# A change to a kernel

A Trainium2 kernel in Tile. Each change is traced through the code before it is run; then its result is given, and at the end why.

## The inputs

From the reference program:

~~~python
D_MODEL = 2048
BATCH = 1
SEQ = 256
DEPTH = 1
DN_HEAD_DIM = 128
DN_HEADS = (D_MODEL // 2) // DN_HEAD_DIM
DN_WIDTH = DN_HEADS * DN_HEAD_DIM
CONV_WIDTH = 4
CHUNK = 64
POOL_WINDOWS = (2, 4, 8, 16)
POOL_GROUPS = len(POOL_WINDOWS)
POOL_WIDTH = D_MODEL - DN_WIDTH
POOL_GROUP_DIM = POOL_WIDTH // POOL_GROUPS
MIX_WIDTH = DN_WIDTH + POOL_WIDTH
IN_COLS = 4 * DN_WIDTH + 2 * DN_HEADS + POOL_WIDTH
N_EXPERTS = 16
N_GROUPS = 4
EXPERTS_PER_GROUP = N_EXPERTS // N_GROUPS
TOP_K = 2
D_EXPERT = 1024
DISPATCH_BLOCK = 128
PLE_DIM = 256
ALPHA = (2.0 * DEPTH) ** 0.25
BETA_INIT = (8.0 * DEPTH) ** -0.25
LN_EPS = 1e-5
RMS_EPS = 1e-6
kernel_name = "hybrid_deltanet_pool_groupmoe_deepnorm"
_drawn_inputs = setup_inputs
def setup_inputs(seed: int = 0) -> dict:
    key = jax.random.key(seed)
    ks = jax.random.split(key, 24)
    f32 = jnp.float32
    nrm = lambda k, shape: jax.random.normal(k, shape, f32)
    dt = jnp.exp(jax.random.uniform(ks[5], (DEPTH, DN_HEADS), f32, math.log(1e-3), math.log(1e-1)))
    return {
        "x": nrm(ks[0], (BATCH, SEQ, D_MODEL)),
        "p": nrm(ks[1], (DEPTH, BATCH, SEQ, PLE_DIM)),
        "w_in": nrm(ks[2], (DEPTH, D_MODEL, IN_COLS)) * D_MODEL ** -0.5,
        "conv_w": nrm(ks[3], (DEPTH, CONV_WIDTH, 3 * DN_WIDTH)) * CONV_WIDTH ** -0.5,
        "a_log": jnp.log(jax.random.uniform(ks[4], (DEPTH, DN_HEADS), f32, 1.0, 16.0)),
        "dt_bias": dt + jnp.log(-jnp.expm1(-dt)),
        "dn_norm_w": 1.0 + 0.02 * nrm(ks[6], (DEPTH, DN_HEAD_DIM)),
        "pool_w": nrm(ks[7], (DEPTH, POOL_GROUPS, POOL_GROUP_DIM, POOL_GROUP_DIM)) * POOL_GROUP_DIM ** -0.5,
        "pool_scale": 1.0 + 0.1 * nrm(ks[8], (DEPTH, POOL_WIDTH)),
        "w_out": nrm(ks[9], (DEPTH, MIX_WIDTH, D_MODEL)) * (MIX_WIDTH ** -0.5 * BETA_INIT),
        "ln1_g": 1.0 + 0.02 * nrm(ks[10], (DEPTH, D_MODEL)),
        "ln1_b": 0.02 * nrm(ks[11], (DEPTH, D_MODEL)),
        "w_router": nrm(ks[12], (D_MODEL, N_EXPERTS)) * D_MODEL ** -0.5,
        "b_router": 0.01 * nrm(ks[13], (N_EXPERTS,)),
        "w_e_gate": nrm(ks[14], (DEPTH, N_EXPERTS, D_MODEL, D_EXPERT)) * D_MODEL ** -0.5,
        "w_e_up": nrm(ks[15], (DEPTH, N_EXPERTS, D_MODEL, D_EXPERT)) * D_MODEL ** -0.5,
        "w_e_down": nrm(ks[16], (DEPTH, N_EXPERTS, D_EXPERT, D_MODEL)) * (D_EXPERT ** -0.5 * BETA_INIT),
        "ln2_g": 1.0 + 0.02 * nrm(ks[17], (DEPTH, D_MODEL)),
        "ln2_b": 0.02 * nrm(ks[18], (DEPTH, D_MODEL)),
        "w_ple_proj": nrm(ks[19], (DEPTH, PLE_DIM, D_MODEL)) * (PLE_DIM ** -0.5 * BETA_INIT),
        "w_ple_gate": nrm(ks[20], (DEPTH, D_MODEL, D_MODEL)) * D_MODEL ** -0.5,
    }
def setup_inputs(seed=0):
    import zlib
    import numpy as np
    out = dict(_drawn_inputs(seed))
    spreads = {}
    factors = {'dn_norm_w': 3.555, 'ln2_g': 2.948, 'ln2_b': 2.963}
    for name, (base, spread) in spreads.items():
        noise = np.random.default_rng([zlib.crc32(name.encode()), seed]).standard_normal(out[name].shape)
        drawn = base * np.exp(spread * noise) if base else spread * noise
        out[name] = __import__('jax').numpy.asarray(drawn.astype(out[name].dtype))
    for name, factor in factors.items():
        out[name] = (out[name] * factor).astype(out[name].dtype)
    return out
~~~

## The kernel

This version passes the check below. Parts that the changes do not touch are left out, as marked.

~~~python
import math
from collections import deque
from itertools import chain
from contextlib import ExitStack
import concourse.bass as bass
import concourse.tile as tile
from concourse import mybir
from concourse.bass import ds
F32 = mybir.dt.float32
F32R = mybir.dt.float32r
I32 = mybir.dt.int32
AF = mybir.ActivationFunctionType
# ... lines 13 to 15 left out
D = 2048
S = 256
NB = S // 128
NE = 16
DE = 1024
PLE = 256
SL = 64
FAR = 4096.0
KC = D // 128
# ... lines 25 to 31 stand in the diff
DA, DS, DU, DT, DV, DW, DR, DN = (6, 8), (12, 10), (3, 3), (4, 4), (6, 2), (3, 3), (4, 4), (14, 8)
DH = 128
NH = 8
CONV = 4
ALPHA = 2.0 ** 0.25
LN_EPS = 1e-5
RMS_EPS = 1e-6
def trunk(tc, x, p, w_in, conv_w, a_log, dt_bias, dn_norm_w, pool_w, pool_scale, w_out,
          ln1_g, ln1_b, w_router, b_router, w_e_gate, w_e_up, w_e_down, ln2_g, ln2_b,
# ... lines 41 to 43 left out
    with es:
        es.enter_context(tc.manual_schedule())
        const = es.enter_context(tc.tile_pool(name="const", bufs=1, side="left"))
        rawH = es.enter_context(tc.tile_pool(name="rawH", bufs=4, side="left"))
# ... lines 48 to 50 left out
        ident = const.tile([128, 128], F32, name="ident")
# ... lines 52 to 57 left out
        nc.gpsimd.affine_select(ident, ones, pattern=[[-1, 128]], base=0, channel_multiplier=1,
# ... lines 59 to 76 left out
        mhalf = const.tile([128, 1], F32, name="mhalf")
# ... lines 78 to 80 left out
        slot = const.tile([128, SL], F32, name="slot")
        nc.gpsimd.iota(slot, pattern=[[1, SL]], base=0, channel_multiplier=0, allow_small_or_imprecise_dtypes=True)
        tri4 = const.tile([128, 4, 4], F32, name="tri4")
# ... lines 84 to 88 left out
        def rsqrt(dst, src):
# ... lines 90 to 92 left out
            nc.gpsimd.tensor_tensor(dst, src, mhalf.to_broadcast([128, n]), op=ALU.pow)
        hlH = head.enter_context(tc.tile_pool(name="hlH", bufs=8, side="left"))
        ypool = head.enter_context(tc.tile_pool(name="ypool", bufs=1, side="left"))
        yh = ypool.tile([128, KC, S], F32R, name="yh")
        yl = ypool.tile([128, KC, S], F32R, name="yl")
# ... lines 98 to 101 left out
        pp = post.enter_context(tc.tile_pool(name="pp", bufs=4, space=PSUM))
        pd = mix.enter_context(tc.tile_pool(name="pd", bufs=4, space=PSUM))
        xh = dn.tile([128, KC, S], F32R, name="xh")
        xl = dn.tile([128, KC, S], F32R, name="xl")
# ... lines 106 to 113 left out
        xs = [[t1k("x0"), t1k("x1")] for t in range(NB)]
# ... lines 115 to 213 left out
        def delta(hg, st):
# ... lines 215 to 315 left out
            for n, b in enumerate(LEVELS):
# ... lines 317 to 331 left out
                pt = psd("pt").rearrange("p (u c) -> p u c", c=64)
# ... lines 333 to 419 left out
            for hp in range(2):
# ... lines 421 to 426 left out
                yy = y[:, 2 * hp:2 * hp + 2]
# ... lines 428 to 468 left out
        bg = deque([gates()])
        evs, pools = deque(), deque()
        def step():
            for q in (evs, pools, bg):
                while q:
                    try:
                        next(q[0])
                        break
                    except StopIteration:
                        q.popleft()
        def conv(kind, hg, h0, ps):
            hp = (h0, h0 + 1)
            cb = {h: {"q": 0, "k": 8, "v": 16}[kind] + 4 * hg + h for h in hp}
            acc = {h: t256("acc") for h in hp}
# ... lines 483 to 530 left out
                w = rawH.tile([128, 4, 256], F32, name="raw", tag="raw")
# ... lines 532 to 539 left out
        raws = deque([lambda: rawH.tile([128, 2, 512], F32, name="raw", tag="raw")])
        def stream(srcs):
            for s in srcs:
                raws.rotate(1)
                raw = raws[0]()
                nc.sync.dma_start(raw, s.rearrange("(k p) c -> p k c", p=128))
                hi = hlH.tile([128, 2, 512], F32R, name="hi", tag="hl")
                lo = hlH.tile([128, 2, 512], F32R, name="lo", tag="hl")
                for k in range(2):
                    nc.scalar.copy(hi[:, k], raw[:, k])
                    nc.vector.tensor_sub(lo[:, k], raw[:, k], hi[:, k])
                    yield (hi, lo)
        def win_srcs():
            for kind, hg in order:
                c = base[kind] + 512 * hg
                for k in range(0, KC, 2):
                    yield w_in[k * 128:(k + 2) * 128, c:c + 512]
        def wout_srcs():
            for cs, ks in wout_order:
                for c in cs:
                    for k in ks:
                        yield w_out[k * 128:(k + 2) * 128, c * 512:(c + 1) * 512]
        wout_order = [((0, 1), (8, 10, 12, 14, 0, 2)), ((0, 1), (4, 6)), ((2,), range(0, KC, 2)), ((3,), range(0, KC, 2))]
        ws = stream(chain(win_srcs(), wout_srcs()))
        ready = deque()
        for n in range(LOOK):
            xload(n)
            xpose(2 * n)
            for _ in range(2):
                ready.append(next(ws))
        for gidx, (kind, hg) in enumerate(order):
            if kind == "q":
                bg.append(delta(hg, st[hg]))
            banks = [pp.tile([128, 2, 256], F32, name="pp", tag="pp") for _ in range(2)]
            for k0 in range(0, KC, 2):
                if gidx == 0:
                    if LOOK + k0 // 2 < 4:
                        xload(LOOK + k0 // 2)
                    if k0 + 2 * LOOK < KC:
                        xpose(k0 + 2 * LOOK)
                hi, lo = ready[0]
                for bk in range(2):
                    nxt = next(ws, None)
                    if nxt:
                        ready.append(nxt)
                    for h in (2 * bk, 2 * bk + 1):
                        hc = slice(h * 128, (h + 1) * 128)
                        o = banks[bk][:, h % 2]
                        for k in range(2):
                            kk = k0 + k
                            first = kk == 0 and h % 2 == 0
                            last = kk == KC - 1
                            for n, (a, b) in enumerate(((hi, xh), (hi, xl), (lo, xh))):
                                nc.tensor.matmul(o, a[:, k, hc], b[:, kk], start=(first and n == 0), stop=(last and n == 2),
                                                 skip_group_check=True)
                        if h % 2 and k0 == KC - 2:
                            evs.append(evac(kind, hg, h - 1, banks[bk]))
                        step()
                ready.popleft()
                ready.popleft()
            if gidx == 0:
                xs = None
        acc = {}
        def wout(c, ks, first, last):
            if first:
                acc[c] = [pp.tile([128, 512], F32, name="pp", tag="pp") for _ in range(NB)]
            for k0 in ks:
                hi, lo = ready[0]
                for k in range(2):
                    nxt = next(ws, None)
                    if nxt:
                        ready.append(nxt)
                    for t in range(NB):
                        ts_ = slice(t * 128, (t + 1) * 128)
                        for n, (a, b) in enumerate(((yh, hi), (yh, lo), (yl, hi))):
                            nc.tensor.matmul(acc[c][t], a[:, k0 + k, ts_], b[:, k], start=(first and k0 == ks[0] and k == 0 and n == 0),
                                             stop=(last and k0 == ks[-1] and k == 1 and n == 2))
                        step()
                ready.popleft()
                ready.popleft()
        for c in (0, 1):
            wout(c, wout_order[0][1], True, False)
# ... lines 622 to 628 stand in the diff
        spool["raw"] = rawH
# ... lines 630 to 635 stand in the diff
            return hl.tile([128, 1040], dtype, name=name, tag="hl")[:, 0:1024]
        def n16(name):
            return const.tile([128, NB, NE], F32, name=name)
        pm_ = post.enter_context(tc.tile_pool(name="pm", bufs=3, space=PSUM))
        plg = post.enter_context(tc.tile_pool(name="plg", bufs=1, space=PSUM))
        def pm():
            return pm_.tile([128, 512], F32, name="pm", tag="pm")
        rw = hl_tile("rw")
        wr, wg1, wb1 = (rw[:, n * 256:(n + 1) * 256].rearrange("p (k e) -> p k e", e=NE) for n in range(3))
        sums = rw[:, 768:800].rearrange("p (a e) -> p a e", e=NE)
        br = rw[:, 800:816]
        cols = hl_tile("cols")
        nc.scalar.dma_start(wr, w_router.rearrange("(k p) e -> p k e", p=128))
        nc.scalar.dma_start(br, b_router[None, :].to_broadcast([128, NE]))
        for n, v in enumerate((ln1_g, ln1_b, ln2_g, ln2_b)):
            nc.scalar.dma_start(cols[n * KC:(n + 1) * KC, 0:128], v.rearrange("(b c) -> b c", c=128))
        for n, v in enumerate((ln1_g, ln1_b)):
# ... lines 653 to 655 left out
        nc.gpsimd.tensor_tensor(below, le, ident, op=ALU.subtract)
        lncol = const.tile([128, 4, KC], F32, name="lncol")
        ln1p = const.tile([128, 2, 2, 8], F32, name="ln1p")
        gw, bw = (const.tile([128, NE], F32, name=n) for n in ("gw", "bw"))
        def router_weights():
# ... lines 661 to 663 left out
            nc.tensor.transpose(ps[:, 0:64], cols[0:64, 0:128], ident[0:64, 0:64])
            for j in range(2):
                nc.tensor.transpose(ps[:, 64 + j * 16:80 + j * 16], cols[0:16, 640 + j:896:2], ident[0:16, 0:16])
            yield
            nc.vector.tensor_copy(lncol.rearrange("p a k -> p (a k)"), ps[:, 0:64])
            nc.vector.tensor_copy(ln1p.rearrange("p j n q -> p (j n q)"), ps[:, 64:96])
            for n, v in enumerate((wg1, wb1)):
                nc.vector.tensor_tensor(v, wr, lncol[:, n, :, None].to_broadcast([128, KC, NE]), op=ALU.mult)
                nc.vector.tensor_reduce(sums[:, n], v.rearrange("p k e -> p e k"), axis=AX.X, op=ALU.add)
# ... lines 673 to 679 left out
            nc.vector.tensor_tensor(bw, ps[:, 16:32], br, op=ALU.add)
# ... lines 681 to 683 left out
        def rows256(w, row):
            return w[row, :].rearrange("(p j) f -> p j f", j=2)
# ... lines 686 to 689 left out
        todo = deque((("rows", w, e * D + q * 256, j), "whole") for e in range(NE) for w in (wg, wu) for q in range(8) for j in range(2))
        loaded = deque()
        def begin(tag):
            n = min(SLOTS[tag][1], len(todo))
            raw, slot_ = slot_tile(tag), [tag, n]
            new = [todo.popleft() for _ in range(n)]
            srcs = [v for v, _ in new]
            parts = [raw[:, i * 1024:(i + 1) * 1024] for i in range(n)]
            if n == 2 and srcs[0][0] == srcs[1][0] == "rows" and srcs[0][1:3] == srcs[1][1:3]:
                load(rows256(srcs[0][1], slice(srcs[0][2], srcs[0][2] + 256)), raw)
            else:
                for v, part in zip(srcs, parts):
# ... lines 702 to 708 stand in the diff
            cs = slice(c * 512, (c + 1) * 512)
            for t in range(NB):
                nc.vector.scalar_tensor_tensor(x1[:, t, cs], xr[:, t], ALPHA, acc[t], op0=ALU.mult, op1=ALU.add)
            for t in range(NB):
                nc.vector.bn_stats(stats[:, t, c], x1[:, t, cs])
            yield
            xT = hl_tile("xT").rearrange("p (t k c) -> p t k c", t=NB, c=128)
            for t in range(NB):
                ps = pm()
                for j in range(4):
                    d = c * 512 + j * 128
                    nc.tensor.transpose(ps[:, j * 128:(j + 1) * 128], x1[:, t, d:d + 128], ident)
                nc.scalar.copy(xT[:, t].rearrange("p k c -> p (k c)"), ps)
# ... lines 722 to 727 left out
        bg.append(router_weights())
        def run(gen):
            for _ in gen:
                pass
        for cs, ks in wout_order[1:]:
            for c in cs:
                xr = slot_tile("pre").rearrange("p (t c) -> p t c", t=NB)
                nc.sync.dma_start(xr, x[:, c * 512:(c + 1) * 512].rearrange("(t p) c -> p t c", p=128))
                for k0 in ks:
                    wout(c, (k0,), c > 1 and k0 == ks[0], k0 == ks[-1])
                    if (c == 2 and k0 % 4 == 2 or c == 3) and len(loaded) < 2 * RING:
# ... lines 739 to 751 stand in the diff
        def layer_stats(tag):
            mv = const.tile([128, NB, 2], F32, name="mv" + tag)
            rs = const.tile([128, NB], F32, name="rs" + tag)
            for t in range(NB):
                nc.vector.bn_aggr(mv[:, t], stats[:, t])
            nc.vector.tensor_scalar(rs, mv[:, :, 1], LN_EPS, None, op0=ALU.add)
# ... lines 758 to 760 left out
        def busy(n):
            ps = pm()
            for _ in range(n):
                nc.tensor.matmul(ps, ident, rw[:, 0:512], start=True, stop=True)
        busy(B0)
        nmr = const.tile([128, NB], F32, name="nmr")
        nc.vector.scalar_tensor_tensor(nmr, mv[:, :, 0], -1.0, rs, op0=ALU.mult, op1=ALU.mult)
        def standardise(c):
            for t in range(NB):
                v = x1[:, t, c * 512:(c + 1) * 512]
                nc.scalar.activation(v, v, AF.Identity, bias=nmr[:, t:t + 1], scale=rs[:, t:t + 1])
        standardise(0)
        pr, sel, w4, gate, M, posx = (n16(n) for n in ("pr", "sel", "w4", "gate", "M", "posx"))
        c2 = [const.tile([128, NB], F32, name=f"c2{i}") for i in range(3)]
        q4 = [cols[:, n:n + 128].rearrange("p (n i j) -> p n i j", i=4, j=4) for n in (384, 512)]
        g4 = [const.tile([128, 8], F32, name=f"g4{i}") for i in range(2)]
        bc = lambda a, n: a[:, :, None].to_broadcast([128, NB, n])
        for t in range(NB):
            nc.vector.scalar_tensor_tensor(pr[:, t], gw, mv[:, t, 0:1], pL[:, t], op0=ALU.mult, op1=ALU.subtract)
        nc.vector.tensor_scalar(c2[0], rs, -1.0, None, op0=ALU.mult)
        for t in range(NB):
            nc.vector.scalar_tensor_tensor(pr[:, t], pr[:, t], c2[0][:, t:t + 1], bw, op0=ALU.mult, op1=ALU.add)
        nc.vector.tensor_reduce(c2[0], pr, axis=AX.X, op=ALU.max)
        nc.vector.tensor_tensor(pr, pr, bc(c2[0], NE), op=ALU.subtract)
        nc.scalar.activation(pr, pr, AF.Exp)
        for c in range(1, 4):
            standardise(c)
        def ranks(dst, v, n):
            a, b = q4[0][:, 0:n], q4[1][:, 0:n]
            vj = v[:, :, None, :].to_broadcast([128, n, 4, 4])
            vi = v[:, :, :, None].to_broadcast([128, n, 4, 4])
            nc.vector.tensor_tensor(a, vj, vi, op=ALU.is_equal)
            nc.vector.tensor_tensor(b, vj, vi, op=ALU.is_gt)
            nc.vector.tensor_tensor(a, a, tri4[:, None].to_broadcast([128, n, 4, 4]), op=ALU.mult)
            nc.vector.tensor_add(a, a, b)
            nc.vector.tensor_reduce(dst, a, axis=AX.X, op=ALU.add)
        g44 = lambda a: a.rearrange("p t (g i) -> p (t g) i", i=4)
        ranks(g44(sel), g44(pr), 8)
        nc.vector.tensor_scalar(sel, sel, 1.5, None, op0=ALU.is_lt)
        nc.vector.tensor_mul(w4, pr, sel)
        nc.vector.tensor_reduce(g4[0], g44(w4), axis=AX.X, op=ALU.add)
        ranks(g4[1].rearrange("p (t g) -> p t g", g=4), g4[0].rearrange("p (t g) -> p t g", g=4), NB)
        nc.vector.tensor_scalar(g4[1], g4[1], 0.5, None, op0=ALU.is_lt)
        gb = g4[1][:, :, None].to_broadcast([128, 8, 4])
        nc.vector.tensor_tensor(g44(M), g44(sel), gb, op=ALU.mult)
        ps = pm().rearrange("p (a e) -> p a e", e=NE)
        nc.tensor.matmul(ps[:, 0], below, M[:, 0], start=True, stop=True)
        nc.tensor.matmul(ps[:, 1], all1, M[:, 0], start=True, stop=False)
        nc.tensor.matmul(ps[:, 1], below, M[:, 1], start=False, stop=True)
        nc.tensor.matmul(ps[:, 2], all1, M[:, 0], start=True, stop=False)
        nc.tensor.matmul(ps[:, 2], all1, M[:, 1], start=False, stop=True)
# ... lines 812 to 823 stand in the diff
            nc.vector.tensor_mul(w4, pr, M)
            nc.vector.tensor_reduce(c2[0], w4, axis=AX.X, op=ALU.add)
            nc.vector.reciprocal(c2[1], c2[0])
            nc.vector.tensor_tensor(gate, w4, bc(c2[1], NE), op=ALU.mult)
        nbk = const.tile([128, NE], F32, name="nbk")
        cnt = const.tile([128, NE], F32, name="cnt")
        ntot = const.tile([128, 1], F32, name="ntot")
        ntoti = const.tile([128, 1], I32, name="ntoti")
        head.close()
        keep = es.enter_context(tc.tile_pool(name="keep", bufs=1, side="left"))
        r0 = keep.tile([128, NB, D], F32, name="r0")
        evac = es.enter_context(tc.tile_pool(name="evac", bufs=6, side="right"))
        def keep_tile(name, dtype=F32):
            return keep.tile([128, 1040], dtype, name=name, tag="X", bufs=4)
        def x_tiles():
            return [keep_tile("X")[:, 0:1024].rearrange("p (k s) -> p k s", s=128) for _ in range(2)]
# ... lines 840 to 845 stand in the diff
            eng.tensor_tensor(lo, raw, hi, op=ALU.subtract)
            return hi, lo
        def onehot(q):
            P = keep.tile([128, NB, 2, SL], F32, name="P", tag="P", bufs=2)
            for t in range(NB):
                nc.vector.tensor_tensor(P[:, t], slot[:, None, :].to_broadcast([128, 2, SL]),
                                        posx[:, t, 2 * q:2 * q + 2, None].to_broadcast([128, 2, SL]), op=ALU.is_equal)
            return P
        P0 = onehot(0)
# ... lines 855 to 857 left out
        psum = es.enter_context(tc.tile_pool(name="psum", bufs=4, space=PSUM))
        def pa():
            return psum.tile([128, 512], F32, name="pa", tag="pa")
        def pt():
            return psum.tile([128, 512], F32, name="pt", tag="pt")
# ... lines 863 to 869 stand in the diff
                for t in range(NB):
                    for a, v in enumerate(HALVES):
                        nc.tensor.matmul(ps[v], P[:, t, a], x1[:, t, c * 512:(c + 1) * 512], start=(t == 0), stop=(t == NB - 1))
                return ps
            def pairs(c, ps):
                v = xg[c // 2][:, c % 2 * 512:(c % 2 + 1) * 512].rearrange("p (q j r) -> p q j r", q=2, j=2)
                (nc.vector.tensor_copy if c % 2 else nc.scalar.copy)(v, ps.rearrange("p (q r j) -> p q j r", q=2, j=2))
            def turned(c):
                ps = pt()
                for i in range(4):
                    d = c % 2 * 512 + i * 128
                    nc.tensor.transpose(ps[:, i * 128:(i + 1) * 128], xg[c // 2][:, d:d + 128], ident)
                return ps
# ... lines 883 to 897 stand in the diff
            for c in range(1, 4):
                was = pick(c)
                yield
                pairs(c, was)
                now = turned(c - 1)
                yield
                put(c - 1, now)
                was = now = None
            yield
            now = turned(3)
            yield
            put(3, now)
        def gu_evac(acc, raws, tile=evac_tile):
            raw = tile()
            yield
            nc.scalar.copy(raw, acc)
            yield
            yield
            raws.append(raw)
        def hs_tile():
            if len(HS) % 2 == 0:
                pair.append(slot_tile(hs_tag(len(HS) // 2)))
            return pair[-1][:, len(HS) % 2 * 512:(len(HS) % 2 + 1) * 512]
        def hs_tag(pr):
            return "raw" if pr < 4 else "pre"
        HS, pair = [], []
        def hidden(raws, out, tile=hs_tile, temp=evac_tile):
            tr = []
            yield
            for raw in raws:
                ps = pt()
                for f in range(4):
                    nc.tensor.transpose(ps[:, f * 128:(f + 1) * 128], raw[:, f * 128:(f + 1) * 128], ident)
# ... lines 931 to 934 left out
            nc.scalar.activation(h, tr[0], AF.Tanh, scale=0.5)
            yield
            yield
            nc.vector.scalar_tensor_tensor(h, h, 1.0, tr[0], op0=ALU.add, op1=ALU.mult)
            hs = tile()
            nc.vector.tensor_mul(hs, h, tr[1])
            yield
            yield
            yield
            out.append(hs.rearrange("p (f a s) -> p a f s", a=2, s=SL))
        def gu_matmuls(acc, X, kk, w):
# ... lines 946 to 961 stand in the diff
        s1 = [const.tile([128, NB], F32, name=f"s1{i}") for i in range(4)]
        ei = const.tile([128, 1], I32, name="ei")
        gv = const.tile([128, 1], F32, name="gv")
# ... lines 965 to 971 stand in the diff
                nc.gpsimd.affine_select(tri[:, 0], tri[:, 0], pattern=[[1, NE], [-1, NE]], base=0, channel_multiplier=0,
                                        compare_op=ALU.is_gt, fill=0.0)
                nc.vector.tensor_tensor(tri[:, 1], nbk[:, None, :].to_broadcast([128, NE, NE]), tri[:, 0], op=ALU.mult)
                first, ind, v16, own = sm
                sum_(first, tri[:, 1])
                nc.vector.tensor_add(v16, first, nbk)
                nc.vector.tensor_scalar(ind, first, icnt, None, op0=ALU.is_le)
                nc.vector.tensor_scalar(v16, v16, icnt, None, op0=ALU.is_gt)
                nc.vector.tensor_mul(ind, ind, v16)
                nc.vector.tensor_mul(v16, ind, slot[:, 0:NE])
                sum_(s1[0][:, 0:1], v16)
                nc.vector.tensor_copy(ei, s1[0][:, 0:1])
                nc.vector.tensor_mul(v16, ind, first)
                sum_(s1[0][:, 0:1], v16)
                nc.vector.tensor_sub(s1[1][:, 0:1], icnt, s1[0][:, 0:1])
                nc.vector.tensor_scalar(s1[1][:, 0:1], s1[1][:, 0:1], float(SL), float(SL), op0=ALU.mult, op1=ALU.add)
# ... lines 988 to 993 left out
                Pv = misc[:, 512:512 + NB * SL].rearrange("p (t s) -> p t s", s=SL)
                for t in range(NB):
                    nc.vector.tensor_scalar(Pv[:, t], slot, s1[2][:, t:t + 1], None, op0=ALU.is_equal)
                e = nc.sync.value_load(ei[0:1, 0:1], min_val=0, max_val=NE - 1)
                Xv = hl_tile("Xv").rearrange("p (k s) -> p k s", s=SL)
# ... lines 999 to 1008 stand in the diff
                for v in HALVES:
                    nc.scalar.activation(gv[v], ps[0:SL, 0:1], AF.Copy, scale=0.5)
                raws, hv = [], []
                for w in (wg, wu):
                    acc = pa()
                    for kk in range(KC):
                        src = rows256(w, ds(e * D + kk // 2 * 256, 256))[:, kk % 2:kk % 2 + 1]
                        gu_matmuls(acc, lambda kk: Xv[:, kk], kk, load(src, hl_tile("raw")))
                    run(gu_evac(acc, raws))
                Xv = acc = None
                run(hidden(raws, hv, lambda: hl_tile("hv")[:, 0:512]))
                raws = None
                ps = pt()
                for t in range(NB):
                    nc.tensor.transpose(ps[0:SL, t * 128:(t + 1) * 128], Pv[:, t], ident)
# ... lines 1024 to 1029 stand in the diff
                    for f0 in range(0, 8, 2):
                        src = wd[ds(e * DE + f0 * 128, 256), cs].rearrange("(k p) c -> p k c", p=128)
                        w = load(src, hl_tile("raw"))
# ... lines 1033 to 1038 stand in the diff
                    for t in range(NB):
                        ps = pt()
# ... lines 1041 to 1048 stand in the diff
        LAST = len(CH) - 1
        FINE = 2
        EMB = {32 * 9 + 12: (0, 1), 32 * 11 + 12: (2, 3)}
        left = len(todo)
        plain, todo = todo, deque()
        for i, v in enumerate(plain, NE * 2 * KC - left):
            for n in EMB.get(i, ()):
                todo.append((("cols", cols_src(w_ple_proj, 0, PLE, n * 512, 512)), "split"))
            todo.append(v)
        at = {}
        def spread(n, first, last):
            return [first + i * (last - first) // max(n - 1, 1) for i in range(n)]
        for c, (c0, w) in enumerate(CH):
            npc = w // 128
            total = NE * npc
            plan = {}
            if c:
                p0, pw_ = CH[c - 1]
                per = 1024 // pw_
                if c > FINE:
                    for n, i in enumerate(GATES if c == LAST else spread(KC // per, *GSP)):
                        plan.setdefault(i, []).append(("gate", n * per, cols_src(w_ple_gate, p0, pw_, n * per * 128, per * 128)))
                else:
                    for cb, i in enumerate(spread(KC, *GHP)):
# ... lines 1073 to 1077 left out
                    plan.setdefault(KEEP[n], []).append(("keep", n, cols_src(w_ple_gate, c0, w, n * 512, 512)))
            at[c] = plan
            for i in range(total):
                for what, _, src in plan.get(i, ()):
                    if src is not None:
                        todo.append((("cols", src), what if what in ("hold", "keep") else "split"))
# ... lines 1084 to 1091 stand in the diff
                return
# ... lines 1093 to 1111 stand in the diff
                raw, tag, kind = loaded.popleft()
                if kind == "hold":
                    held[kind].append((raw, tag))
                    raw = None
                    continue
                if kind == "keep":
                    hi, lo = late_pair()
                    nc.scalar.copy(hi, raw)
# ... lines 1120 to 1133 left out
        ready = deque()
        def take():
            nxt = next(sp, None)
            if nxt:
                ready.append(nxt)
# ... lines 1139 to 1144 stand in the diff
            raw, tag = next_piece()
            use(*args, raw)
            freed(tag)
        def combine_cols(q, bank):
            P = onehot(q)
# ... lines 1150 to 1152 left out
            for a, v in enumerate(HALVES):
                for t in range(NB):
                    nc.tensor.matmul(pg[v, q:q + 1], P[:, t, a], gate[:, t, 2 * q + a:2 * q + a + 1], start=(t == 0), stop=(t == NB - 1))
            pg = None
            ps = pt()
            for t in range(NB):
                nc.tensor.transpose(ps[:, t * 128:(t + 1) * 128], P[:, t].rearrange("p n s -> p (n s)"), ident)
            for _ in range(3):
                yield
            nc.scalar.activation(gs[:, q:q + 1], bank[0][:, q:q + 1], AF.Copy, scale=0.5)
            nc.scalar.copy(C[:, q], ps[:, 0:S])
            if q == NE // 2 - 1:
                bank.clear()
            yield
        ends, gq = deque(), deque()
        def estep(q):
            if q:
                try:
                    next(q[0])
                except StopIteration:
                    q.popleft()
# ... lines 1174 to 1176 left out
        def embed_in():
            raw = slot_tile("pre")
# ... lines 1179 to 1181 left out
            ps = pt()
            for k in range(2):
                for t in range(NB):
                    nc.tensor.transpose(ps[:, k * S + t * 128:k * S + (t + 1) * 128], raw[:, t * PLE + k * 128:t * PLE + (k + 1) * 128], ident)
# ... lines 1186 to 1188 left out
            v = slot_tile("pre", F32R)
            nc.scalar.copy(v[:, 0:512], ps)
            nc.vector.tensor_sub(v[:, 512:1024], ps, v[:, 0:512])
            pT.extend((v[:, 0:512], v[:, 512:1024]))
            freed(["pre", 1])
        def embed_out(dst, ps):
            yield
            nc.scalar.copy(dst, ps)
        def embed(n, w):
            for t in range(NB):
                if n == 0:
                    PP[t] = slot_tile("ring")
                ps = pt()
# ... lines 1202 to 1204 left out
                                         start=(k == 0 and i == 0), stop=(k == 1 and i == 2))
                ends.append(embed_out(PP[t][:, n * 512:(n + 1) * 512], ps))
                ps = None
            if n == 3:
                pT.clear()
# ... lines 1210 to 1231 stand in the diff
                C = C[:, 0:2048].rearrange("p (e s) -> p e s", s=S)
                P0 = None
                bank = [pt()]
                ends.append(chain(*(combine_cols(q, bank) for q in range(NE // 2))))
            own = lambda kk, X=X, v=HALVES[e % 2]: X[kk // 8][:, kk % 8, v]
            raws = []
# ... lines 1238 to 1243 stand in the diff
                    step()
                    estep(ends)
                bg.append(gu_evac(acc, raws))
            bg.append(hidden(raws, HS))
        X = own = None
        done = [-1, -1]
        pR, rT = {}, {}
        g2, b2 = lncol[:, 2], lncol[:, 3]
        stats2 = const.tile([128, NB, LAST + 1, 6], F32, name="stats2")
        def combine(c, e, Y):
            w = CH[c][1]
            yy = [evac_tile(F32R)[:, 0:w] for _ in range(2)]
            nc.scalar.activation(yy[0], Y, AF.Copy, scale=gs[:, e:e + 1])
            yield
            nc.vector.scalar_tensor_tensor(yy[1], Y, gs[:, e:e + 1], yy[0], op0=ALU.mult, op1=ALU.subtract)
            done[0] = c * (NE // 2) + e
            Y = None
            for _ in range(CY):
                yield
            if e == 0:
                if w == 512:
                    pR[c] = [pt() for _ in range(NB)]
                else:
                    ps = pt()
                    pR[c] = [ps[:, t * w:(t + 1) * w] for t in range(NB)]
                    ps = None
            for t in range(NB):
                for n in range(2):
                    nc.tensor.matmul(pR[c][t], C[:, e, t * 128:(t + 1) * 128], yy[n], start=(e == 0 and n == 0 and (t == 0 or w == 512)),
                                     stop=(e == NE // 2 - 1 and n == 1), skip_group_check=True)
            if e == NE // 2 - 1:
                yield
                cs = slice(CH[c][0], CH[c][0] + w)
                for t in range(NB):
                    nc.vector.tensor_add(r0[:, t, cs], r0[:, t, cs], pR[c][t])
                del pR[c]
                ends.append(chunk_end(c))
        def rt_tile(dtype):
            return hl.tile([128, 1040], dtype, name="rT", tag="hl")[:, 0:4 * (S + 2)].rearrange("p (k s) -> p k s", k=4)
        def chunk_end(c):
# ... lines 1284 to 1287 left out
            elif kn == 4:
# ... lines 1289 to 1297 left out
            for t in range(NB):
                nc.vector.bn_stats(stats2[:, t, c], r0[:, t, c0:c0 + w])
            yield
            for k0 in range(0, kn, 2):
                yield
                ps = pt()
                for k in range(2):
                    for t in range(NB):
                        d = c0 + (k0 + k) * 128
                        nc.tensor.transpose(ps[:, k * S + t * 128:k * S + (t + 1) * 128], r0[:, t, d:d + 128], ident)
                yield
                for k in range(2):
                    kk = c0 // 128 + k0 + k
                    v = ps[:, k * S:(k + 1) * S]
                    nc.scalar.activation(rT[c][0][:, k0 + k, 0:S], v, AF.Copy, scale=g2[:, kk:kk + 1])
                    if c >= FINE:
                        nc.vector.scalar_tensor_tensor(rT[c][1][:, k0 + k, 0:S], v, g2[:, kk:kk + 1], rT[c][0][:, k0 + k, 0:S],
# ... lines 1315 to 1321 left out
        def scale_row(c):
            c0, w = CH[c]
            gc = hl_tile("gc")[:, 0:w].rearrange("p (k j) -> p k j", j=128)
            nc.gpsimd.tensor_copy(gc, g2[:, c0 // 128:(c0 + w) // 128, None].to_broadcast([128, w // 128, 128]))
            yield
            yield
            ps = pt()
            for k in range(w // 128):
                nc.tensor.transpose(ps[:, k * 128:(k + 1) * 128], gc[:, k], ident)
            gc = None
# ... lines 1332 to 1396 left out
        for _ in range(4):
            step()
        for c, (c0, w) in enumerate(CH):
            npc = w // 128
            wait = deque()
            def item(what, n):
# ... lines 1403 to 1413 left out
                elif what == "gate":
                    g = next_piece()[0]
                    wait.extend((n + j, g) for j in range(per))
            def waiting():
                n, g = wait.popleft()
# ... lines 1419 to 1421 left out
            for e in range(NE // 2):
                while c * (NE // 2) + e - 2 > done[0]:
                    step()
                Y = pa()[:, 0:w]
# ... lines 1426 to 1448 left out
                Y = None
# ... lines 1450 to 1470 left out
        def mean_gate(n, t):
            cs = slice(n % 2 * 512, (n % 2 + 1) * 512)
# ... lines 1473 to 1514 left out
        for _ in range(2):
# ... lines 1516 to 1532 left out
        ps = pt()
# ... lines 1534 to 1537 left out
        ps = None
# ... lines 1539 to 1569 left out
~~~

## The check

Each version is built for the chip and then run in the instruction-level simulator with its race detector on. The run must end, and the outputs must be finite and agree with the reference within bounds. A version can fail by a data race, a semaphore race, a deadlock, NaN or inf, wrong values, a read of memory that it has not written, or a refusal by the build. The simulator fills memory that was never written with NaN and refuses most reads of bytes that still belong to an earlier tile. Tile gives a tile its slot at its first write; tiles of one tag take their slots in the order in which the code first writes them, while other ready work may be reordered; a deadlock over slots is found when the kernel is built.

## Change 1, to the kernel above

~~~diff
--- before.py
+++ after.py
@@ -25,7 +25,7 @@
 LOOK = 3
 LOOKP = 2
 B0, B1 = 5, 1
-RING, HTS, HLN, OVER = 5, 3, 8, 2
+RING, HTS, HLN = 5, 3, 8
 SW, ADDV = 6, (7,)
 GATES, KEEP, GSP, GHP, CR, CE, CY, GY = (9, 13, 15, 18), (22, 24, 26, 28), (8, 30), (11, 60), 24, 26, 2, 0
 G0, G1 = 14, 15
@@ -622,7 +622,7 @@
         while evs or pools or bg:
             step()
         mix.close()
-        SLOTS = {"ring": (RING, 2), "ht": (HTS, 2), "pre": (6, 1), "raw": (4, 1)}
+        SLOTS = {"ring": (RING, 2), "ht": (HTS, 2), "pre": (6, 1), "raw": (4, 1), "hl": (HLN, 1), "X": (4, 1)}
         tok = es.enter_context(tc.tile_pool(name="tok", bufs=1, side="right"))
         hl = es.enter_context(tc.tile_pool(name="hl", bufs=HLN, side="right"))
         spool = {n: es.enter_context(tc.tile_pool(name=n, bufs=SLOTS[n][0], side="right")) for n in ("ring", "pre")}
@@ -630,6 +630,10 @@
         x1 = tok.tile([128, NB, D], F32, name="x1", tag="x1")
         def slot_tile(tag, dtype=F32):
             bufs, n = SLOTS[tag]
+            if tag == "hl":
+                return hl_tile("lent", dtype)
+            if tag == "X":
+                return keep_tile("lent", dtype)[:, 0:1024]
             return spool[tag].tile([128, 1024 * n], dtype, name=tag, tag=tag, bufs=bufs)
         raws.append(lambda: slot_tile("pre").rearrange("p (k c) -> p k c", k=2))
         def hl_tile(name, dtype=F32):
@@ -702,7 +706,6 @@
                     load(rows256(v[1], slice(v[2], v[2] + 256))[:, v[3]:v[3] + 1] if v[0] == "rows" else v[1], part)
             for part, (_, kind) in zip(parts, new):
                 loaded.append((part, slot_, kind))
-        row4 = {}
         stats = const.tile([128, NB, 4, 6], F32, name="stats")
         pL = plg.tile([128, NB, NE], F32, name="pL")
         def mixed(c, xr, acc):
@@ -739,13 +742,8 @@
                         begin("ring")
                 bg.append(mixed(c, xr, acc.pop(c)))
                 xr = None
-                if c == 1:
-                    for n, v in (("g", ln1_g), ("b", ln1_b)):
-                        for h in range(2):
-                            row4[n, h] = hl_tile("row")
-                            nc.scalar.dma_start(row4[n, h], v[None, h * 1024:(h + 1) * 1024].to_broadcast([128, 1024]))
-        for tag in ("raw", "pre"):
-            for _ in range(SLOTS[tag][0]):
+        for tag, n in (("raw", 4), ("pre", 6), ("hl", 2)):
+            for _ in range(n):
                 begin(tag)
         while bg:
             step()
@@ -812,12 +810,13 @@
         busy(B1)
         nc.vector.tensor_scalar(posx, M, -FAR, FAR, op0=ALU.mult, op1=ALU.add)
         nc.vector.tensor_tensor(posx, posx, ps[:, 0:2], op=ALU.add)
-        def choice():
+        def beyond():
             nc.vector.tensor_scalar(nbk, cnt, float(SL), None, op0=ALU.is_gt)
             for n in range(2, S // SL):
                 nc.vector.scalar_tensor_tensor(nbk, cnt, float(n * SL), nbk, op0=ALU.is_gt, op1=ALU.add)
             nc.vector.tensor_reduce(ntot, nbk, axis=AX.X, op=ALU.add)
             nc.vector.tensor_copy(ntoti, ntot)
+        def choice():
             nc.vector.tensor_reduce(c2[1], pr, axis=AX.X, op=ALU.add)
             nc.vector.reciprocal(c2[2], c2[1])
             nc.vector.tensor_tensor(pr, pr, bc(c2[2], NE), op=ALU.mult)
@@ -840,6 +839,9 @@
         spool["ht"] = keep
         for _ in range(HTS):
             begin("ht")
+        for _ in range(2):
+            begin("X")
+        nc.gpsimd.memset(r0, 0.0)
         def split(raw, tile=hl_tile, eng=nc.vector):
             hi, lo = tile("hi", F32R), tile("lo", F32R)
             nc.scalar.copy(hi, raw)
@@ -863,7 +865,27 @@
         def evac_tile(dtype=F32):
             return evac.tile([128, 512], dtype, name="evac", tag="evac")
         HALVES = (slice(0, SL), slice(SL, 128))
-        def gather(P, X, raw=False):
+        def scaled_in(v, ps, k, n, eng):
+            for i in range(n):
+                g, b = (ln1p[:, (k + i) % 2, a, (k + i) // 2:(k + i) // 2 + 1] for a in range(2))
+                if eng is nc.vector:
+                    nc.vector.tensor_scalar(v[:, i], ps[:, i], g, b, op0=ALU.mult, op1=ALU.add)
+                else:
+                    nc.scalar.activation(v[:, i], ps[:, i], AF.Identity, bias=b, scale=g)
+        def channels(t, k):
+            d = k // 2 * 256 + k % 2
+            return x1[:, t, d:d + 256 - k % 2:2]
+        def gather0(P, X):
+            for c in range(4):
+                ps = pt().rearrange("p (k s) -> p k s", s=128)
+                for i in range(4):
+                    for t in range(NB):
+                        nc.tensor.matmul(ps[:, i], channels(t, 4 * c + i), P[:, t].rearrange("p n s -> p (n s)"),
+                                         start=(t == 0), stop=(t == NB - 1))
+                scaled_in(X[c // 2][:, c % 2 * 4:c % 2 * 4 + 4], ps, 4 * c, 4, nc.vector if c % 2 else nc.scalar)
+                ps = None
+                yield
+        def gather(P, X):
             xg = [hl_tile("xg") for _ in range(2)]
             def pick(c):
                 ps = pt()
@@ -883,15 +905,7 @@
             def put(c, ps):
                 v = X[c // 2][:, c % 2 * 4:c % 2 * 4 + 4]
                 ps = ps.rearrange("p (k s) -> p k s", s=128)
-                if not raw:
-                    (nc.vector.tensor_copy if c % 2 else nc.scalar.copy)(v, ps)
-                    return
-                for i in range(4):
-                    g, b = (ln1p[:, i % 2, n, 2 * c + i // 2:2 * c + i // 2 + 1] for n in range(2))
-                    if c % 2:
-                        nc.vector.tensor_scalar(v[:, i], ps[:, i], g, b, op0=ALU.mult, op1=ALU.add)
-                    else:
-                        nc.scalar.activation(v[:, i], ps[:, i], AF.Identity, bias=b, scale=g)
+                scaled_in(v, ps, 4 * c, 4, nc.vector if c % 2 else nc.scalar)
             was, now = pick(0), None
             yield
             pairs(0, was)
@@ -946,16 +960,35 @@
             for h, v in enumerate(HALVES):
                 nc.tensor.matmul(acc[v], X(kk), w[:, h * 512:(h + 1) * 512], start=(kk == 0), stop=(kk == KC - 1))
         gs = const.tile([128, NE // 2], F32, name="gs")
+        beyond()
         Xs = [x_tiles()]
-        run(gather(P0, Xs[0], True))
-        choice()
-        for t in range(NB):
-            for h in range(2):
-                v = x1[:, t, h * 1024:(h + 1) * 1024]
-                nc.vector.tensor_tensor(v, v, row4["g", h], op=ALU.mult)
-                nc.vector.tensor_tensor(v, v, row4["b", h], op=ALU.add)
-                nc.scalar.mul(r0[:, t, h * 1024:(h + 1) * 1024], v, ALPHA)
-        row4 = None
+        first = gather0(P0, Xs[0])
+        for _ in range(2):
+            next(first)
+        lna = const.tile([128, 2, KC], F32, name="lna")
+        def residual():
+            nc.vector.tensor_scalar(lna, lncol[:, 0:2], ALPHA, None, op0=ALU.mult)
+            for c in range(4):
+                cs = slice(c * 512, (c + 1) * 512)
+                for a in range(2):
+                    gc = hl_tile("gc")[:, 0:512].rearrange("p (k j) -> p k j", j=128)
+                    nc.gpsimd.tensor_copy(gc, lna[:, a, 4 * c:4 * c + 4, None].to_broadcast([128, 4, 128]))
+                    for _ in range(3):
+                        yield
+                    ps = pt()
+                    for k in range(4):
+                        nc.tensor.transpose(ps[:, k * 128:(k + 1) * 128], gc[:, k], ident)
+                    gc = None
+                    yield
+                    for t in range(NB):
+                        v = ps
+                        if a == 0:
+                            v = evac_tile()
+                            nc.vector.tensor_tensor(v, x1[:, t, cs], ps, op=ALU.mult)
+                        nc.vector.tensor_add(r0[:, t, cs], r0[:, t, cs], v)
+                        v = None
+                        yield
+                    ps = None
         icnt = const.tile([128, 1], F32, name="icnt")
         nc.gpsimd.memset(icnt, 0.0)
         sm = [v[:, 0] for v in (pr, sel, w4, M)]
@@ -965,7 +998,7 @@
         sum_ = lambda o, v: nc.vector.tensor_reduce(o, v, axis=AX.X, op=ALU.add)
         def overflow():
             trips = nc.values_load(ntoti[0:1, 0:1], min_val=0, max_val=(2 * S - 1) // (SL + 1))
-            with tc.For_i(0, trips, 1):
+            with tc.If(trips > 0, preferred_fallthrough_block=False), tc.For_i(0, trips, 1):
                 misc = hl_tile("misc")
                 tri = misc[:, 0:512].rearrange("p (n i j) -> p n i j", i=NE, j=NE)
                 nc.gpsimd.memset(tri[:, 0], 1.0)
@@ -999,10 +1032,9 @@
                 for c in range(2):
                     ps = pt().rearrange("p (j s) -> p j s", s=SL)
                     for i in range(8):
-                        d = c * 1024 + i // 2 * 256 + i % 2
                         for t in range(NB):
-                            nc.tensor.matmul(ps[:, i], x1[:, t, d:d + 256 - i % 2:2], Pv[:, t], start=(t == 0), stop=(t == NB - 1))
-                    nc.scalar.copy(Xv[:, c * 8:c * 8 + 8], ps)
+                            nc.tensor.matmul(ps[:, i], channels(t, 8 * c + i), Pv[:, t], start=(t == 0), stop=(t == NB - 1))
+                    scaled_in(Xv[:, c * 8:c * 8 + 8], ps, 8 * c, 8, nc.scalar)
                 ps = pt()
                 for t in range(NB):
                     nc.tensor.matmul(ps[0:SL, 0:1], Pv[:, t], s1[3][:, t:t + 1], start=(t == 0), stop=(t == NB - 1))
@@ -1024,6 +1056,7 @@
                 Cv = hl_tile("Cv", F32R)[:, 0:S]
                 nc.scalar.copy(Cv[0:SL], ps[0:SL, 0:S])
                 nc.scalar.copy(Cv[SL:128], ps[0:SL, 0:S])
+                misc = tri = Pv = ps = None
                 for c in range(4):
                     cs = slice(c * 512, (c + 1) * 512)
                     Y = pa()
@@ -1033,6 +1066,7 @@
                         for i, v in enumerate(HALVES):
                             f = f0 + i
                             nc.tensor.matmul(Y[v], hv[0][:, f // 4, f % 4], w[:, i * 512:(i + 1) * 512], start=(f0 == 0), stop=(f0 == 6))
+                        w = None
                     yy = hl_tile("yy", F32R).rearrange("p (n c) -> p n c", n=2)
                     nc.scalar.activation(yy[:, 0], Y, AF.Copy, scale=gv)
                     nc.vector.scalar_tensor_tensor(yy[:, 1], Y, gv, yy[:, 0], op0=ALU.mult, op1=ALU.subtract)
@@ -1041,8 +1075,10 @@
                         for n in range(2):
                             nc.tensor.matmul(ps, Cv[:, t * 128:(t + 1) * 128], yy[:, n], start=(n == 0), stop=(n == 1))
                         nc.vector.tensor_add(r0[:, t, cs], r0[:, t, cs], ps)
+                        ps = None
+                    Y = yy = None
                 nc.vector.tensor_scalar(icnt, icnt, 1.0, None, op0=ALU.add)
-                misc = tri = Pv = Xv = raws = hv = acc = Cv = Y = yy = ps = None
+                raws = hv = Cv = None
         def cols_src(w, r0_, rn, c0, cn):
             return w[r0_:r0_ + rn, c0:c0 + cn].rearrange("(k p) c -> p k c", p=128)
         CH = [(0, 512), (512, 512), (1024, 512), (1536, 256), (1792, 256)]
@@ -1084,8 +1120,17 @@
                 n = 1024 // w * 128
                 e, q = i // (2 * npc) * 2 + i % 2, i % (2 * npc) // 2
                 todo.append((("cols", cols_src(wd, e * DE + q * n, n, c0, w)), "whole"))
-        spare = deque()
-        owed = []
+        spare = {1: deque(), 2: deque()}
+        owed = ["X"] * 2
+        def lend():
+            while todo:
+                if spare[2]:
+                    begin(spare[2].popleft())
+                elif len(spare[1]) > 1:
+                    for _ in range(2):
+                        begin(spare[1].popleft())
+                else:
+                    return
         def freed(slot_):
             slot_[1] -= 1
             if slot_[1]:
@@ -1093,19 +1138,18 @@
             if slot_[0] in owed:
                 owed.remove(slot_[0])
             else:
-                spare.append(slot_[0])
-                while todo and spare:
-                    begin(spare.popleft())
+                spare[SLOTS[slot_[0]][1]].append(slot_[0])
+                lend()
         held = {k: deque() for k in ("hold", "keep")}
         late = deque()
         def late_tile(dtype=F32):
-            return slot_tile((late or spare).popleft(), dtype)[:, 0:1024]
+            return slot_tile((late or spare[1] or spare[2]).popleft(), dtype)[:, 0:1024]
         def late_pair():
             if late2:
                 return late2.pop(0), late2.pop(0)
             if len(late) > 1:
                 return late_tile(F32R), late_tile(F32R)
-            v = slot_tile(spare.popleft(), F32R)
+            v = slot_tile(spare[2].popleft(), F32R)
             return v[:, 0:1024], v[:, 1024:2048]
         def pieces():
             while loaded:
@@ -1139,6 +1183,8 @@
         def next_piece():
             take()
             return ready.popleft()
+        choice()
+        overflow()
         for _ in range(LOOKP):
             take()
         def with_piece(use, *args):
@@ -1210,22 +1256,20 @@
                 freed(["pre", 1])
         for e in range(NE):
             pr = e // 2
-            if e == OVER:
-                while bg:
-                    step()
-                overflow()
+            if e == 1:
+                ends.append(residual())
             if e == 7:
                 owed.extend(["pre"] * 2)
             if e == 8:
-                owed.extend(["ring"] * 2)
+                owed.extend(["ring"] * 2 + ["hl"] * 2)
                 ends.append(embed_in())
             if e % 2 == 0:
                 X = Xs[pr]
                 owed.append(hs_tag(pr))
-                if e + 2 < NE:
-                    P0 = onehot(pr + 1)
-                    Xs.append(x_tiles())
-                    bg.append(gather(P0, Xs[-1]))
+            elif e + 1 < NE:
+                P0 = onehot(pr + 1)
+                Xs.append(x_tiles())
+                bg.append(gather(P0, Xs[-1]))
             if e == NE - 1:
                 C = tok.tile([128, 4096], F32R, name="C", tag="x1")
                 late2 = [C[:, 2048 + n * 1024:3072 + n * 1024] for n in range(2)]
@@ -1238,6 +1282,8 @@
             for m in range(2):
                 acc = pa()
                 for kk in range(KC):
+                    if e == m == 0 and kk in (0, 4):
+                        next(first)
                     for n in EMB.get(32 * e + KC * m + kk, ()):
                         embed(n, next_piece()[0])
                     with_piece(gu_matmuls, acc, own, kk)
~~~

### Trace

1. The diff, in order.
- `OVER` goes.
- `SLOTS` gains `"hl": (8, 1)` and `"X": (4, 1)`, and `slot_tile` routes both to `hl_tile` and `keep_tile`.
- `row4` goes (four `hl` tiles). The prefill becomes raw 4, pre 6, hl 2, and later ht 3 and X 2.
- `choice` is split into `beyond` and `choice`.
- `r0` gets a memset.
- New: `scaled_in`, `channels`, `gather0`, `lna`, `residual`. `put` always scales.
- `overflow` gains an `If`, scales `Xv`, drops names earlier, and moves before the expert loop.
- `spare` becomes two queues with `lend`, and `owed` starts with two X.
- The expert loop allocates the next X at odd `e`, and `next(first)` runs at kk 0 and 4.

2. Does the channel order survive? `channels(t, k)` starts at `k // 2 * 256 + k % 2` with step 2. For k=5 it reads 513, 515, ..., 767, which is 128 elements (513:768:2). `scaled_in` with k=4, i=1 picks `ln1p[:, 1, a, 2]`, which is block 2, odd channels. The old `put` used `i % 2` and `2 * c + i // 2`, so c=1, i=1 also gives 1 and 2. In `overflow`, k = 8c runs i to 7; k=15 gives j=1, q=7 and columns 1793 to 2047. The three agree.

3. `gather0` shapes: `lhsT` is [128 tokens, 128 channels], `rhs` is [128, 128 slots], and `ps[:, i]` is 512 bytes of one 2 KiB bank. Each group runs t=0 with start and t=1 with stop before the next group starts. A later start clears the bits over the bank but not the data, as the Trainium skill's PSUM page states. Groups 0 to 2 are complete by then, so their sums stay.

4. Is X complete before use? Two `next(first)` calls write c=0 and c=1, that is X[0] for kk 0 to 7. At e=0, m=0, kk=0 the third call writes X[1][:, 0:4], and at kk=4 the fourth writes X[1][:, 4:8]. The first read of X[1] is kk=8. The generator has exactly four yields, so no StopIteration is raised.

5. Do the lent X slots block the second X pair? Pieces in order: ring 10, raw 4, pre 6, hl 2, ht 6, X 2, total 30. Expert 0 consumes 32 pieces. The X pieces are numbers 29 and 30, so both are used inside e=0. `Xs[1]` is created at e=1 and written by `put` later. `owed = ["X"] * 2` absorbs both frees, so the tag is never lent again.

6. Is the later gather finished in one expert? At e=1 `bg` holds `gu_evac`, `hidden` and `gather`. `gu_evac` costs 3 steps. `hidden` prints 6 yields, plus those in left-out lines 931 to 934. `gather` has 1 + 6 + 2 = 9 yields and its last `put` in a tenth step. That is about 20 to 24 steps against 32 `step()` calls. At e=13, `pr + 1` is 7, and at e=15 `e + 1 < NE` is false. The pair in use plus the pair being filled fill four slots.

7. Are the names and contents right when `overflow` runs early? `sm` aliases `pr, sel, w4, M` at [:, 0] as scratch. `choice()` stands directly before `overflow()`, so `gate` has been computed from `pr` and `M`. `pr = e // 2` rebinds the name only in the later loop. `beyond()` writes `ntoti` before `values_load`. `P0` was built from `posx` earlier, and no printed line writes `posx` after it.

8. `hl` slots in `overflow`: two are lent pieces that nothing frees until e=0. `rw` and `cols` have had their last printed use by then. Even counting both as occupied, four slots remain. The first half holds `misc`, `Xv` and a weight tile; then `Xv` has had its last reader and `hv` comes. The second half holds `hv`, `Cv`, `w`, `yy`, since `misc` has its last reader before the column loop and the last matmul that reads `w` precedes `yy`. Four fit, exactly in that worst counting, so the build should find a slot.

9. Values of r0. Old: ALPHA * (x1 * g + b). New: `memset(r0, 0.0)`, the overflow adds, then `residual`. `lna` is ALPHA times `lncol[:, 0:2]`, with channel k*128+p on partition p. `gc[:, k]` is constant along its free axis, so its transpose repeats the channel row on every token partition. a=0 adds x1 * g * ALPHA and a=1 adds b * ALPHA. Both adds read one PSUM operand each, and GpSimd touches only SBUF (`lna`, `gc`, `r0`). The sum is the same up to rounding.

10. Does x1 outlive `residual`? It starts at e=1 and has 4 * 2 * 6 = 48 yields, against 32 `estep` calls per expert, so it ends during e=2. `C` takes tag `x1` at e=15. For `pt`, `residual` holds one bank, and `gather` or `hidden`, one at a time from `bg`, holds at most two. That is three of four.

11. Unused slots: outside the first pair, a slot holding no token now gets the bias in X rather than 0. `hidden` stays finite. The `P` column for that slot is zero, so `gs` and `C` are zero there and nothing is added.

12. Lending: `lend` begins singles in pairs, so the row parity of two-piece loads is kept. With one todo item left the second `begin` has n=0: a token is lost, but that tile is never written and takes no slot. At e=8 `hl` is owed twice; those pieces clear in about one expert, while the first split piece comes at index 32*9+12. Could an idle `pre` token collide with an HS tile? At e=8 to 11 the HS tiles and embedding tiles hold about three of six, so a later piece still finds a slot. `late_pair` takes from `spare[2]`, while `late_tile` now prefers singles. By KEEP position 22 of 32, with well over ten pieces of lookahead, `todo` should be empty and double slots returned. The left-out lines of `late` do not allow an exact count.

13. Space: `lna` adds 128 bytes per partition; the total cannot be formed. The `If` around `For_i` uses the value loaded just above it. The Trainium skill does not say how a builder treats that nesting.

14. Forecast: no printed line yields a fault. The riskiest access is the second X pair reusing slots lent to weights, closed by the 30 pieces against 32 consumed and by `owed = ["X"] * 2`. The remaining risk is a slot deadlock in `hl` around `overflow` or in the late pieces. A pass is expected.

Verdict before the run: it passes the check (chance of passing: 73 in 100).

### Result

The version deadlocked.

~~~text
DeadlockException: Deadlock detected!
Tile misc_5022 (needed by I-5009, BassTileConditionalBlock from kernel.py::1001) is waiting for a slot of tag 'hl' of pool 'hl' (bufs=8); only 2 of that tag's slots are held (by lent_4815, lent_4817), but this control-flow block can't start until as many are free as its body uses.
If the tiles on a line above must be live at the same time, raise bufs= for their tag or give some of them another tag.
  line 1612, in kernel: with tile.TileContext(nc) as tc:
~~~

## Trying a fix

The message says that the block needing `misc_5022` cannot start: of the 8 slots of `hl`, `lent_4815` and `lent_4817` hold 2, and the 6 free are fewer than its body uses. Both come from `("hl", 2)` in the changed prefill, whose pieces are freed only in expert 0, after `overflow()`. Step 8 counted four simultaneously live tiles. The body, however, names `misc`, `Xv`, 32 gate and up weights, `hv`, `Cv`, and per column chunk four weights and one `yy`; rotating these likely touches all 8 slots, and the block reserves them at entry. A repair must leave `hl` unlent until that block is behind. Beginning the two pieces directly after `overflow()` does so and keeps the lending; the body prints no `X` tile, so those lent slots may stay.

~~~diff
--- before.py
+++ after.py
@@ -743,5 +743,5 @@
                 bg.append(mixed(c, xr, acc.pop(c)))
                 xr = None
-        for tag, n in (("raw", 4), ("pre", 6), ("hl", 2)):
+        for tag, n in (("raw", 4), ("pre", 6)):
             for _ in range(n):
                 begin(tag)
@@ -1186,4 +1186,6 @@
         choice()
         overflow()
+        for _ in range(2):
+            begin("hl")
         for _ in range(LOOKP):
             take()
~~~

With no `hl` piece lent, all 8 slots can be free at the block. The order becomes ring 10, raw 4, pre 6, ht 6, X 2, hl 2: still 30 pieces, with even starts for pairs and both X pieces used inside expert 0. The rebuilt `todo` starts with the same expert rows. No tile is added. A slot shortage in the later experts or a fault in the nested `If`, hidden so far, remains the main risk. Chance of passing: 77 in 100.

The patched version passed the check.

The pass confirms that nothing lent from `hl` at the block's entry is enough to build it. The patched version was not run on a chip. The patch cures the fault and gives up only the early start of two loads, now behind `overflow()`. That a repair "must leave `hl` unlent" is stronger than shown: the message asks only that enough slots are free when the block starts. Lending two slots of a separate tag would also keep `hl` free at the block, if SBUF has room for them.

## Why change 1 failed

A control-flow block is ordered as one unit, and the slots that its body takes for tiles first written in it must be free before it starts; the rule is in the message. Under this kernel's `tc.manual_schedule()`, a tile whose last reader is written after the block cannot give its slot up in time, because that reader is ordered behind the block. Before the change nothing was lent from `hl`, and `overflow()` ran at `e == OVER`, after `bg` had drained.

On a chip. The build stops while the instructions are being ordered, so no program exists and nothing reaches a chip.

The trace in hindsight. Step 8 had the decisive fact, "two are lent pieces that nothing frees until e=0", and then concluded "Four fit ... so the build should find a slot". It took peak liveness as the measure, as if the block took slots one by one like straight-line code.

The printed code gave the warning: `load(src, hl_tile("raw"))` stands in a loop that the body unrolls. The number of slots that the body uses had to be asked for.

Step 12 looked at the `hl` debt only at e=8, long after the block. Step 14 named a slot deadlock in `hl` around `overflow` as a remaining risk, yet still forecast a pass. Apart from the deadlock, step 9 is wrong that "Both adds read one PSUM operand each": for `a == 0` the multiply reads `ps`, and the add reads `r0` and the `evac_tile()` in SBUF. No instruction there takes two PSUM tensors, so the slip does no harm.

To carry over. When a change lends slots of a tag to long-lived tiles, or moves an `If`/`For_i` block ahead of their last readers, check that the free slots of that tag cover every slot of it that the block's body takes, not just its peak of live tiles.
